# A change to a kernel

A Trainium2 kernel in raw Bass. Each change is traced through the code before it is run; then its result is given, and at the end why.

## The inputs

From the reference program:

~~~python
D_MODEL = 1024
BATCH = 1
SEQ = 1024
DEPTH = 1
HEAD_A = 64
N_HEADS_A = 8
C_A = N_HEADS_A * HEAD_A
R_DECAY = 64
R_ICLR = 64
R_VRES = 32
GN_EPS = HEAD_A * 1e-5
C_B = 512
CONV_W = 3
C_C = 512
POOL_WINDOWS = (2, 4, 8, 16)
N_POOL_GROUPS = 4
G_C = C_C // N_POOL_GROUPS
N_BRANCH = 3
BRANCH_W = 512
NORM_EPS = 1e-6
N_RWKV_IN = 4 * C_A + R_DECAY + R_ICLR
N_CONV_IN = 4 * C_B
N_POOL_IN = 2 * C_C
N_GATE_IN = N_BRANCH * D_MODEL
N_IN = N_RWKV_IN + N_CONV_IN + N_POOL_IN + N_GATE_IN
N_META = 16
CHUNK = 64
META_PAD = (-N_META) % CHUNK
N_FGROUPS = 4
FGROUP_DIM = 128
F_WIDTH = N_FGROUPS * FGROUP_DIM
N_HEADS = 8
HEAD_DK = 128
HEAD_DV = 128
QK_WIDTH = N_HEADS * HEAD_DK
V_WIDTH = N_HEADS * HEAD_DV
QKV_WIDTH = 2 * QK_WIDTH + V_WIDTH
CONV_K = 5
SPLIT_SIZES = (F_WIDTH, QKV_WIDTH, V_WIDTH, 4 * N_HEADS, D_MODEL, D_MODEL)
IN_WIDTH = sum(SPLIT_SIZES)
N_GROUPS = 8
EXPERTS_PER_GROUP = 8
N_EXPERTS = N_GROUPS * EXPERTS_PER_GROUP
TOP_K = 2
D_EXPERT = 256
def setup_inputs(seed=0):
    out = dict(first_inputs(seed))
    for name, value in second_inputs(seed + 1).items():
        if name != "x":
            out[name + "_2"] = value
    return out
def setup_inputs(seed=0):
    import zlib
    import numpy as np
    out = dict(_drawn_inputs(seed))
    spreads = {}
    factors = {'rwkv_w_up': 8.0,
     'rwkv_a0': 3.107,
     'rwkv_gn_b': 4.422,
     'a_log_bwd_2': 2.744,
     'out_norm_g_2': 3.628,
     'b_router_group_2': 17.89,
     'b_router_expert_2': 23.167}
    for name, (base, spread) in spreads.items():
        noise = np.random.default_rng([zlib.crc32(name.encode()), seed]).standard_normal(out[name].shape)
        drawn = base * np.exp(spread * noise) if base else spread * noise
        out[name] = jnp.asarray(drawn.astype(out[name].dtype))
    for name, factor in factors.items():
        out[name] = (out[name] * factor).astype(out[name].dtype)
    return out
~~~

## The kernel

This version passes the check below. Parts that the changes do not touch are left out, as marked.

~~~python
from contextlib import ExitStack, nullcontext
import numpy as np
import concourse.bass as bass
from concourse import mybir
F32 = mybir.dt.float32
I32 = mybir.dt.int32
F32R = mybir.dt.float32r
ALU = mybir.AluOpType
ACT = mybir.ActivationFunctionType
AX = mybir.AxisListType
ds = bass.ds
P = 128
# ... lines 13 to 19 left out
CT = C_BR // P
# ... lines 21 to 26 left out
GATE_AT = POOL_AT + N_POOL_IN
RC = 64
# ... lines 29 to 42 left out
HD = 2 * HEADS
# ... lines 44 to 49 left out
BT = 64
# ... lines 51 to 71 left out
class Plan:
    def __init__(self, sem, keys):
        self.sem, self.keys, self.n = sem, keys, len(keys)
        self.value = {k: i + 2 for i, k in enumerate(keys)}
# ... lines 76 to 89 left out
class Beside:
    def __init__(self, program):
        self.program = program
        self.place = next(program)
    def upto(self, place):
        while self.place is not None and self.place <= place:
            self.place = next(self.program, None)
# ... lines 97 to 112 left out
class Projection:
    def __init__(self, nc, ctx, name, kept, n_tok, w, dst):
# ... lines 115 to 128 left out
        self.next = 0
# ... lines 130 to 139 left out
class Stretch:
    def __init__(self, stream, turns, *ranges):
# ... lines 142 to 149 left out
        self.base = stream.next
        stream.next += turns * self.per
    def bank_in(self, st):
        bank = st.ps("tile_bank", [P, 2, len(self.pcs), 512])
# ... lines 154 to 163 left out
    def load(self, sp, i, u, width=P, column=None):
        s = self.place(u)
        sp.wait_ge(self.w_split, self.number(i, u) + 1)
        at = self.column_of(i, u, width) if column is None else slice(column, column + width)
        sp.dma_start(self.w_sb[:, s, :, 0:width], self.w[:, :, at]).then_inc(self.w_ld[s], 16)
# ... lines 169 to 176 left out
    def product(self, pe, i, u, width=P, between=None):
        s = self.place(u)
        pe.wait_ge(self.w_split, self.number(i, u) + 3)
        pe.wait_ge(self.evac, self.number(i, u) + 1)
        for n, (a, m) in enumerate(self.pcs):
            for k in range(KT):
                for z, (w_, h_) in enumerate(((self.w_hi, self.h_hi), (self.w_hi, self.h_lo), (self.w_lo, self.h_hi))):
                    last = pe.matmul(self.psum(s, n)[:width, 0:m], w_[:, s, k, 0:width], h_[:, k, a:a + m],
                                     start=(k == 0 and z == 0), stop=(k == KT - 1 and z == 2))
            if between and n < len(self.pcs) - 1:
                between(n)
        last.then_inc(self.mm_done, 1)
    def slices(self, pe, i, u):
# ... lines 190 to 192 left out
        for n, (a, m) in enumerate(self.pcs):
            for k in range(KT):
                for z, (w_, h_) in enumerate(((self.w_hi, self.h_hi), (self.w_hi, self.h_lo), (self.w_lo, self.h_hi))):
# ... lines 196 to 199 left out
                yield
    def share(self, j, turns):
        return range(self.per * j // turns, self.per * (j + 1) // turns)
    def store(self, act, i, u, width=P, func=ACT.Copy):
# ... lines 204 to 206 left out
        for n, (a, m) in enumerate(self.pcs):
# ... lines 208 to 211 left out
    def end_store(self, act):
        for s, q in enumerate(self.stored):
            act.wait_ge(q, 16 * ((self.base + self.turns * self.per + 1 - s) // 2) + 16)
def norm_project(nc, name, src, n_tok, rows, gain, stream, stretches, ident_d, rms_d):
    n_tiles = n_tok // rows
    h_hi, h_lo = stream.h_hi, stream.h_lo
    with ExitStack() as ctx:
# ... lines 219 to 222 left out
        XS, AHEAD = 4, 3
# ... lines 224 to 229 left out
        bank = st.ps("bank", [P, 8, 512])
# ... lines 231 to 241 left out
        for tiles, _, _ in stretches:
# ... lines 243 to 250 left out
        first, first_width, _ = stretches[0]
# ... lines 252 to 319 left out
        def _(pe):
# ... lines 321 to 330 left out
            each_tile(pe, lambda tiles, i, u, width, after: tiles.product(pe, i, u, width))
def conv_branch(nc, pT, conv_w, ybT, tiles):
    with ExitStack() as ctx:
# ... lines 334 to 361 left out
        def _(pe):
            for u in range(tiles.per):
                tiles.product(pe, 0, u)
# ... lines 365 to 406 left out
def pool_branch(nc, pT, pool_w, pool_scale, inv_cnt_d, ycT, tiles):
    with ExitStack() as ctx:
# ... lines 409 to 456 left out
        def _(dve):
# ... lines 458 to 467 left out
            for g, win in enumerate(POOL_WINDOWS):
# ... lines 469 to 472 left out
                while k < win:
# ... lines 474 to 485 left out
        def _(pe):
            for g in range(G):
                for n in range(tiles.per * g // (G - 1), tiles.per * (g + 1) // (G - 1) if g < G - 1 else tiles.per):
                    tiles.product(pe, 0, n)
# ... lines 490 to 496 left out
def rwkv_prepare(nc, pT, prm, blockones_d, chunk_mask_d, ar_d, bk_d, v_d, wc_d, bonus_d, sz_d, tiles):
    columns, mu_lora, w_up, a_up = prm
    with ExitStack() as ctx:
# ... lines 500 to 605 left out
        def _(pe):
            with pe.Fori(0, CT) as j:
                tiles.product(pe, j, 0)
# ... lines 609 to 618 left out
                for u in range(1, 3):
                    tiles.product(pe, j, u)
                for m in range(2):
# ... lines 622 to 625 left out
                    if m == 0:
                        tiles.product(pe, j, 3)
                for u in range(4, tiles.per):
                    tiles.product(pe, j, u)
# ... lines 630 to 687 left out
def rwkv_scan(nc, ar_d, bk_d, v_d, wc_d, masks_d, yT_d, tiles):
    NP = CT
    ROUNDS = 5
    SLOTS = 4
    HERE = NP // 2
    assert tiles.per == RCH and len(tiles.pcs) == 2
    with ExitStack() as ctx:
        st = Stage(nc, ctx, "scan")
        masks = st.sb("masks", [P, 4, RC])
        ar = st.sb("ar", [P, SLOTS, NP, 2, RC])
        bk = st.sb("bk", [P, SLOTS, NP, 2, RC])
        vb = st.sb("v", [P, SLOTS, NP, RC])
        wc = st.sb("wc", [P, NP, RCH])
        S = st.sb("S", [P, 2, NP, RC])
        gb = st.sb("gb", [P, 2, NP, 2, RC])
        gk = st.sb("gk", [P, 2, NP, 2, RC])
        nt0 = st.sb("nt0", [P, NP, RC])
        tok = st.sb("tok", [P, 2, NP, 2, RC])
        vt = st.sb("v_by_tokens", [P, 2, NP, RC])
        gv = st.sb("gv", [P, 2, NP, RC])
        pp = st.sb("p", [P, 2, NP, RC])
        nn = st.sb("powers", [P, 2, NP, 2, RC])
        nti = st.sb("nt_and_one", [P, 2, HERE, RC])
        rhs = st.sb("rhs", [P, NP, RC])
        U = st.sb("U", [P, NP, RC])
        yo = st.sb("y", [P, 2, NP, RC])
        bank = st.ps("bank", [P, 8, 512])
        TILE_B, A_B, B_B, R_B = 0, 2, 4, 6
        tiles.psum = lambda s, n: bank[:, TILE_B + n, :]
        cst = st.sem("consts_loaded")
        ld = st.sems("chunk_loaded", SLOTS)
        zero = st.sem("zeroed")
        stored = st.sems("y_stored")
        rounds = range(1, ROUNDS + 1)
        sides = range(2)
        pairs = (slice(0, HERE), slice(HERE, NP))
        order = [("gb",), ("nT",), ("tok",), ("gk",), ("NT", 1), ("v",), ("NT", 2), ("gv",), ("P", 1)]
        for r in rounds[2:]:
            order += [("NT", r), ("P", r - 1)]
        order += [("P", ROUNDS)]
        on_one_side = (("NT", 1), ("gv",), ("P", ROUNDS))
        pe = Plan(st.sem("pe_straight"), order)
        px = Plan(st.sem("pe_crossed"), [key for key in order if key not in on_one_side])
        dv_keys = []
        for key in order:
            if key[0] in ("gb", "nT", "gk"):
                dv_keys += [(*key, x) for x in sides] + ([("p0",)] if key[0] == "nT" else [])
            elif key[0] == "P" or (key[0] == "NT" and key[1] > 1):
                dv_keys.append(key)
        ac_keys = []
        for key in order:
            if key[0] in ("tok", "v"):
                ac_keys += [(*key, x) for x in sides]
            elif key not in (("gb",), ("nT",), ("gk",), ("P", ROUNDS)):
                ac_keys.append(key)
        dv = Plan(st.sem("dve_prepared"), dv_keys)
        ac = Plan(st.sem("act_prepared"), ac_keys)
        go = Plan(st.sem("pool_prepared"), [("NT", r) for r in rounds[:-1]])
        pr = Plan(st.sem("pe_recurred"), [("rhs",), ("U",), ("dS",), ("Y",)])
        qr = Plan(st.sem("pe_recurred_crossed"), [("rhs",), ("dS",), ("Y",)])
        dr = Plan(st.sem("dve_recurred"), [("rhs", 0), ("rhs", 1), ("sum", 0), ("sum", 1), ("S",), ("Y",)])
        ar_ = Plan(st.sem("act_recurred"), [("U",), ("Y",)])
        block = ctx.enter_context(nc.Block())
        N_LD = 3
        half = [slice(RC * x, RC * x + RC) for x in range(2)]
        heads = [(p, h) for p in range(NP) for h in half]
        away = lambda p, h: h if p < HERE else half[1 - half.index(h)]
        here = lambda p, h: h
        spot_of_powers = lambda r: away if r % 2 else here
        UP_STRICT, UP, LOW_STRICT, EYE = range(4)
        def region(b, at, n, w):
            return bank[:, b, at:at + n * w].rearrange("p (a t) -> p a t", t=w)
        @block.sync
        def _(sp):
            sp.dma_start(masks[:, :, :], masks_d).then_inc(cst, 16)
            sp.dma_start(wc[:, :, :], wc_d.rearrange("(p c) n -> c p n", c=P)).then_inc(cst, 16)
            ar_v = ar_d.rearrange("(p c) n w -> c n p w", c=P)
            bk_v = bk_d.rearrange("(p c) n w -> c n p w", c=P)
            v_v = v_d.rearrange("(p c) (n t) -> c n p t", c=P, t=RC)
            def load(c):
                q = c % SLOTS
                for dst, src in ((ar, ar_v), (bk, bk_v)):
                    sp.dma_start(dst[:, q, :, :, :].rearrange("c p w t -> c p (w t)"),
                                 src[:, c:c + 1, :, :].rearrange("c n p w -> c (n p) w")).then_inc(ld[q], 16)
                sp.dma_start(vb[:, q, :, :], v_v[:, c:c + 1, :, :].rearrange("c n p t -> c (n p) t")).then_inc(ld[q], 16)
            for c in range(SLOTS):
                load(c)
            for c in range(RCH):
                tiles.load(sp, 0, c + 1)
                if c + SLOTS < RCH:
                    pr.wait_turn(sp, c + 1)
                    qr.wait_turn(sp, c + 1)
                    load(c + SLOTS)
        @block.tensor
        def _(t):
            for plan in (pe, px, pr, qr):
                plan.begin(t)
            t.wait_ge(cst, 32)
# ... lines 786 to 801 stand in the diff
                x = key[0]
                a = lambda w: (lambda h, p: ar[h, q, p, w, :])
                b = lambda w: (lambda h, p: bk[h, q, p, w, :])
                both = lambda h, p: ar[h, q, p, :, :].rearrange("c w t -> c (w t)")
                eye = lambda h, p: masks[h, EYE, :]
                if x == "gb":
                    t.wait_ge(ld[q], 16 * N_LD * (c // SLOTS) + 16 * N_LD)
                    if c:
                        ac.wait(t, c - 1, "NT", ROUNDS)
                        dv.wait(t, c - 1, "NT", ROUNDS)
                    last, last_x = products(A_B, 0, 2 * RC, here, away, (b(0), both))
                elif x == "nT":
                    dv.wait_turn(t, c)
                    last, last_x = products(B_B, 0, RC, here, away, (a(0), b(0)))
                elif x == "tok":
                    dv.wait(t, c, "gb", 1)
                    for m in range(2):
                        last, last_x = products(A_B, m * NP * RC // 2, RC, here, away, (b(m), eye))
                elif x == "gk":
                    dv.wait(t, c, "nT", 1)
                    last, last_x = products(B_B, 0, 2 * RC, here, away, (b(1), both))
                elif x == "v":
                    dv.wait(t, c, "gk", 1)
                    last, last_x = products(B_B, 0, RC, here, away, (lambda h, p: vb[h, q, p, :], eye))
                elif x == "gv":
                    ac.wait(t, c, "v", 1)
                    _, last = products(B_B, 0, RC, away, away, (lambda h, p: gk[h, s, p, 0, :], lambda h, p: vt[h, s, p, :]))
                elif x == "NT":
                    r = key[1]
                    o = (r + 1) % 2
                    if r == 1:
                        dv.wait(t, c, "p0")
                        ac.wait(t, c, "tok", 1)
                        n, nt = (lambda h, p: gb[h, s, p, 0, :]), (lambda h, p: nt0[h, p, :])
                        i, to = away, away
                    else:
                        ac.wait(t, c, "NT", r - 1)
                        if r > 2:
# ... lines 840 to 853 stand in the diff
                        dv.wait(t, c, "p0")
                        ac.wait(t, c, "gv")
                    else:
                        dv.wait(t, c, "P", r - 1)
                        ac.wait(t, c, "P", r - 1)
                    ac.wait(t, c, "NT", r)
                    if r < ROUNDS:
                        go.wait(t, c, "NT", r)
                    else:
                        dv.wait(t, c, "NT", r)
                    nt = lambda h, p: nn[h, r % 2, p, 1, :] if p < HERE or r == ROUNDS else nti[h, r % 2, p - HERE, :]
                    i = spot_of_powers(r)
                    to = spot_of_powers(r + 1) if r < ROUNDS else i
                    last, last_x = products(B_B, 0, RC, i, to, (nt, lambda h, p: pp[h, s, p, :]))
                    if r == ROUNDS:
                        last = last_x
                pe.step(last, *key)
                if key not in on_one_side:
                    px.step(last_x, *key)
            def recur(c, x):
                s, q = c % 2, c % SLOTS
                S_ = lambda h, p: S[h, s, p, :]
                U_ = lambda h, p: U[h, p, :]
                a = lambda w: (lambda h, p: ar[h, q, p, w, :])
                tk = lambda m: (lambda h, p: tok[h, s, p, m, :])
                v_ = lambda h, p: vt[h, s, p, :]
                inner = ((U_, lambda h, p: gb[h, s, p, 1, :]), (v_, lambda h, p: gk[h, s, p, 1, :]))
                if x == "rhs":
                    dr.wait_turn(t, c)
                    ar_.wait_turn(t, c)
                    last, last_x = products(R_B, 0, RC, here, away, (a(0), S_))
                elif x == "U":
                    dv.wait(t, c, "P", ROUNDS)
                    dr.wait(t, c, "rhs", 1)
                    _, last = products(R_B, 0, RC, away, away, (lambda h, p: pp[h, s, p, :], lambda h, p: rhs[h, p, :]))
                elif x == "dS":
                    ar_.wait(t, c, "U")
                    last, last_x = products(R_B, 0, RC, away, here, (tk(0), U_), (tk(1), v_))
# ... lines 892 to 902 stand in the diff
            for key in order[:-1]:
                prepare(0, key)
            recur(0, "rhs")
            prepare(0, order[-1])
            for c in range(RCH):
                slices = tiles.slices(t, 0, c)
                more = iter(order if c + 1 < RCH else ())
                def upto(*key):
                    for k in more:
                        prepare(c + 1, k)
                        if k == key:
                            return
                def fill(n):
                    for _ in range(n):
                        next(slices, None)
                upto("gb")
                fill(1)
                recur(c, "U")
                upto("nT")
                fill(1)
                recur(c, "dS")
                upto("tok")
                fill(1)
                upto("gk")
                recur(c, "Y")
                fill(1)
                upto("NT", 1)
                fill(1)
                upto("v")
                for r in rounds[1:]:
                    upto("NT", r)
                    fill(1)
                    upto("P", r - 1)
                    fill(2 if r > 2 else 1)
                fill(2)
                if c + 1 < RCH:
                    recur(c + 1, "rhs")
                upto("P", ROUNDS)
                fill(16)
        @block.vector
        def _(v):
            dv.begin(v)
            dr.begin(v)
            v.memset(S[:, 0, :, :], 0.0).then_inc(zero, 1)
            v.wait_ge(cst, 32)
            spread = lambda m, n: masks[:, m, :].unsqueeze(1).broadcast_to([P, n, RC])
            ups = masks[:, UP_STRICT:UP + 1, :].rearrange("c w t -> c (w t)").unsqueeze(1).broadcast_to([P, HERE, P])
            def prepare(c, key):
                s = c % 2
                x, *w = key
                if x in ("gb", "gk"):
                    z, = w
                    b, g = (A_B, gb) if x == "gb" else (B_B, gk)
                    if key == ("gb", 0) and c >= 2:
                        pr.wait_turn(v, c - 1)
                        qr.wait_turn(v, c - 1)
                    (px if z else pe).wait(v, c, x)
                    dv.step(v.tensor_tensor(g[:, s, pairs[z], :, :].rearrange("c p w t -> c p (w t)"), region(b + z, 0, HERE, 2 * RC), ups, ALU.mult), *key)
                elif x == "nT":
                    z, = w
                    (px if z else pe).wait(v, c, x)
                    dv.step(v.tensor_tensor(nt0[:, pairs[z], :], region(B_B + z, 0, HERE, RC), spread(LOW_STRICT, HERE), ALU.mult), *key)
                elif x == "p0":
                    dv.wait(v, c, "gb", 1)
                    dv.step(v.tensor_tensor(pp[:, s, :, :], gb[:, s, :, 0, :], spread(EYE, NP), ALU.add), x)
                elif x == "NT":
                    r, = w
                    px.wait(v, c, *key)
                    if r > 2:
                        go.wait(v, c, "NT", r - 2)
                    if r < ROUNDS:
                        to, of = nn[:, r % 2, pairs[1], :, :].rearrange("p a x t -> p (a x t)"), bank[:, A_B + 1, 0:2 * HERE * RC]
                    else:
                        to, of = nn[:, r % 2, pairs[1], 1, :], region(A_B + 1, 0, HERE, RC)
                    dv.step(v.tensor_copy(to, of), *key)
                else:
                    r, = w
                    some = pairs[0] if r < ROUNDS else slice(0, NP)
                    pe.wait(v, c, *key)
                    dv.step(v.tensor_tensor(pp[:, s, some, :], pp[:, s, some, :], region(B_B, 0, some.stop, RC), ALU.add), *key)
            def recur(c, x):
                s = c % 2
                if x == "rhs":
                    ac.wait(v, c, "gv")
                    for z, done in enumerate((pr, qr)):
                        done.wait(v, c, "rhs")
                        dr.step(v.tensor_tensor(rhs[:, pairs[z], :], region(R_B + z, 0, HERE, RC), gv[:, s, pairs[z], :], ALU.add), "rhs", z)
                elif x == "dS":
                    for z, done in enumerate((pr, qr)):
                        done.wait(v, c, "dS")
                        dr.step(v.tensor_tensor(S[:, 1 - s, pairs[z], :], S[:, s, pairs[z], :], region(R_B + z, 0, HERE, RC), ALU.add), "sum", z)
                    dr.wait(v, c, "sum", 1)
                    dr.step(v.tensor_tensor(S[:, 1 - s, :, :], S[:, 1 - s, :, :], wc[:, :, c:c + 1].broadcast_to([P, NP, RC]), ALU.mult), "S")
                else:
                    ar_.wait(v, c, "Y")
                    qr.wait(v, c, "Y")
                    dr.step(v.tensor_tensor(yo[:, s, pairs[1], :], yo[:, s, pairs[1], :], region(R_B + 1, 0, HERE, RC), ALU.add), "Y")
# ... lines 1000 to 1022 left out
        def _(a):
# ... lines 1024 to 1027 left out
            def prepare(c, key):
                s = c % 2
                x, *w = key
                if x == "tok":
# ... lines 1032 to 1036 left out
                    ac.step(a.activation(tok[:, s, pairs[z], :, :].rearrange("p a m t -> p m a t"),
                                         bank[:, A_B + z, 0:2 * HERE * RC].rearrange("p (m a t) -> p m a t", m=2, t=RC), ACT.Copy), *key)
                elif x == "v":
                    z, = w
                    (px if z else pe).wait(a, c, x)
                    ac.step(a.activation(vt[:, s, pairs[z], :], region(B_B + z, 0, HERE, RC), ACT.Copy), *key)
                elif x == "gv":
                    pe.wait(a, c, x)
                    ac.step(a.activation(gv[:, s, :, :], region(B_B, 0, NP, RC), ACT.Copy), x)
                elif x == "NT":
                    r, = w
                    pe.wait(a, c, *key)
                    if r == 1:
                        go.wait_turn(a, c)
                        to, of = nn[:, 1, :, :, :].rearrange("p a x t -> p (a x t)"), bank[:, A_B, 0:2 * NP * RC]
                    elif r < ROUNDS:
                        to, of = nn[:, r % 2, pairs[0], :, :].rearrange("p a x t -> p (a x t)"), bank[:, A_B, 0:2 * HERE * RC]
                    else:
                        to, of = nn[:, r % 2, pairs[0], 1, :], region(A_B, 0, HERE, RC)
                    ac.step(a.activation(to, of, ACT.Copy), *key)
                else:
                    px.wait(a, c, *key)
                    ac.step(a.activation(pp[:, s, pairs[1], :], region(B_B + 1, 0, HERE, RC), ACT.Copy), *key)
# ... lines 1060 to 1065 left out
            for c in range(RCH):
# ... lines 1067 to 1073 left out
                ar_.step(a.activation(U[:, :, :], region(R_B, 0, NP, RC), ACT.Copy), "U")
# ... lines 1075 to 1078 left out
                ar_.step(a.activation(yo[:, c % 2, :, :], region(R_B, 0, NP, RC), ACT.Copy), "Y")
# ... lines 1080 to 1086 left out
        def _(g):
            go.begin(g)
            g.wait_ge(cst, 32)
            for c in range(RCH):
                for r in rounds[:-1]:
# ... lines 1092 to 1099 left out
                    go.step(g.tensor_tensor(nti[:, r % 2, :, :], nn[:, r % 2, pairs[1], 1, :],
                                            masks[:, EYE, :].unsqueeze(1).broadcast_to([P, HERE, RC]), ALU.add), "NT", r)
def rwkv_finish(nc, yT_d, bonus_d, sz_d, gn_w, gn_b, blockmean_d, gn_eps_d, yaT, tiles):
    with ExitStack() as ctx:
# ... lines 1104 to 1145 left out
        def _(pe):
# ... lines 1147 to 1161 left out
            tiles.product(pe, 0, 0)
# ... lines 1163 to 1166 left out
            tiles.product(pe, 0, 1)
# ... lines 1168 to 1231 left out
def gate_merge_out(nc, name, n_tok, rows, branches, gates, w_out, post_gain, resid_in, resid_out, neghalf_d, copy=None, router=None):
# ... lines 1233 to 1237 left out
    with ExitStack() as ctx:
# ... lines 1239 to 1266 left out
        gain = st.sb("gain", [P, D]) if post_gain is not None else None
        if router:
            assert post_gain is None and max(kts) == KT and n_tok >= D
# ... lines 1270 to 1298 left out
        bank = st.ps("bank", [P, 8, 512])
# ... lines 1300 to 1350 left out
        def units(eng, step, first=True, opened=None, behind_first=None, spare=None):
            last = KT // 2 - 1
            for n in range(NB):
# ... lines 1354 to 1367 left out
                ks = list(beside_branch[n])
# ... lines 1369 to 1376 left out
        def _(sp):
# ... lines 1378 to 1384 left out
            def load_consts():
                if copy:
                    sp.dma_start(*copy).then_inc(copied, 16)
                if post_gain is not None:
# ... lines 1389 to 1413 left out
        def _(pe):
            pe.sem_inc(prod, 2)
            def multiply(unit, behind):
# ... lines 1417 to 1420 left out
                for c, (a, w) in enumerate(pcs):
                    for k in range(kts[n]):
                        for z, (w_, y_) in enumerate(((wb_hi, y_hi), (wb_hi, y_lo), (wb_lo, y_hi))):
# ... lines 1424 to 1428 left out
            def out_product(i, s):
                pe.wait_ge(staged, 2 * i + s + 3)
                pe.wait_ge(o_rdy, 2 * i + s + 1)
                for c in range(2):
                    for k in range(KT):
                        if c == 0:
                            wait_w_out(pe, k + 1)
                        for z, (m_, w_) in enumerate(((stg_hi, wo_hi), (stg_hi, wo_lo), (stg_lo, wo_hi))):
# ... lines 1437 to 1480 left out
        def _(act):
# ... lines 1482 to 1533 left out
            if not router:
                with act.Fori(0, turns) as i:
                    for s in range(2):
                        if post_gain is not None:
# ... lines 1538 to 1558 left out
        def _(pool):
# ... lines 1560 to 1571 left out
            if post_gain is not None:
# ... lines 1573 to 1585 left out
        def _(dve):
# ... lines 1587 to 1590 left out
            def split_unit(n, i, s):
                at = number(n, i, s)
                k = kts[n]
                dve.wait_ge(wb_ld[s], pair_loads(n, i))
                dve.wait_ge(prod, at + 1)
                dve.tensor_copy(wb_hi[:, s, 0:k, :], wb[:, s, 0:k, :]).then_inc(wb_hi_rdy, 1)
                dve.wait_ge(wb_hi_rdy, at + 1)
                dve.tensor_tensor(wb_lo[:, s, 0:k, :], wb[:, s, 0:k, :], wb_hi[:, s, 0:k, :].bitcast(F32), ALU.subtract).then_inc(wb_split, 1)
            def gate_unit(unit, behind):
                n, i, s = unit
                at = number(*unit)
                if behind:
                    split_unit(*behind)
                dve.wait_ge(prod, at + 3)
                dve.wait_ge(sig, at + 1)
                total = lambda a, w: mT[:, ds(2 * i + s, 1), a:a + w].rearrange("p a t -> p (a t)")
                for q, (a, w) in enumerate(pcs):
                    ins = dve.tensor_tensor(tmp[:, a:a + w] if n else total(a, w), gate[:, s, a:a + w], bank[:, 4 * s + q, 0:w], ALU.mult)
                ins.then_inc(used, 1)
                if n:
                    dve.wait_ge(used, at + 3)
# ... lines 1612 to 1638 left out
            def stage(i, s):
                at = mT[:, :, ds(i * (2 * rows) + s * rows, rows)]
                dve.tensor_copy(stg_hi[:, s, :, :], at).then_inc(stg_hi_rdy, 1)
                dve.wait_ge(stg_hi_rdy, 2 * i + s + 1)
                dve.tensor_tensor(stg_lo[:, s, :, :], at, stg_hi[:, s, :, :].bitcast(F32), ALU.subtract).then_inc(staged, 1)
# ... lines 1644 to 1647 left out
            if post_gain is not None:
                dve.wait_ge(gain_ld, 16)
            def finish(i, s):
# ... lines 1651 to 1653 left out
                if post_gain is None:
# ... lines 1655 to 1709 left out
def heads_qkv(nc, p2T, taps_d, ones_d, eps_d, qT_d, kT_d, vT_d, tiles):
    with ExitStack() as ctx:
# ... lines 1712 to 1730 left out
        bank = st.ps("bank", [P, 2, 512])
# ... lines 1732 to 1795 left out
        def _(t):
            pp.begin(t)
            t.wait_ge(ones_rdy, 1)
            with t.Fori(0, HEADS // PER) as g:
                for u in range(PER):
# ... lines 1801 to 1812 left out
                    for n in range(TPH - 1):
                        tiles.product(t, g, TPH * u + n)
                    head_sums((0, 1))
                    tiles.product(t, g, TPH * u + TPH - 1, between=lambda c: head_sums((2 * c + 2, 2 * c + 3)))
# ... lines 1817 to 1830 left out
        def _(a_):
# ... lines 1832 to 1834 left out
            def roots(h):
                for j, (q, c) in enumerate(sums):
# ... lines 1837 to 1870 left out
def fourier_and_decays(nc, p2T, chan_d, fold_d, yfT, alog_d, dtb_d, dirs_d, chunk_mask_d, ident_d, gc_d, tot_d, etot_d, sc_d):
    with ExitStack() as ctx:
# ... lines 1873 to 1902 left out
        bank = st.ps("bank", [P, 8, 512])
# ... lines 1904 to 1960 left out
        def _(t):
# ... lines 1962 to 1985 left out
            for g in range(G):
# ... lines 1987 to 1989 left out
                if g == 1:
                    t.wait_ge(ld, 16 * 9)
                    for n, (src, q) in enumerate(((gc, (dv, 9)), (b, (ac, 1)))):
                        t.wait_ge(*q)
                        for c in range(NCH):
                            at = n * (NCH * HD) + c * HD
                            last = t.transpose(bank[:ROWS, D_B, at:at + HD], src[:, c * ROWS:(c + 1) * ROWS], ident[:HD, :HD])
# ... lines 1997 to 2107 left out
def delta_scan(nc, p2T, qT_d, kT_d, vT_d, gc_d, etot_d, sc_d, dmask_d, strict_d, ident_d, eye_d, gout_d, ydT):
    R, N, H = ROWS, LEN, HEADS
    CA = 64
    ROUNDS = 5
# ... lines 2112 to 2114 left out
    with ExitStack() as ctx:
# ... lines 2116 to 2140 left out
        S = st.sb("S", [P, 2, 2, P])
# ... lines 2142 to 2150 left out
        bank = st.ps("bank", [P, 8, 512])
        U_B, DS_B, O_B, NT_B, P_B, A_B = 0, 1, 2, (3, 4), (5, 6), 7
# ... lines 2153 to 2177 left out
        a_place = {("v", 0): 2, ("v", 1): 3, ("v", 2): 4, ("k", 0): 5, ("k", 1): 6, ("k", 2): 7,
                   ("diff", 0): 2, ("clamp", 0): 3, ("diff", 1): 4, ("clamp", 1): 5,
                   **{key: 11 + i for i, key in enumerate(FILLS)}, **{("T", u): 18 + u for u in range(TU)}}
        d_place = {"square": 1, "ms": 2, "rstd": 2, ("y", 0): 8, ("y", 1): 9, ("y", 2): 10}
        pe_order = [("n", f) for f in range(NF)]
        for i, w in enumerate(powers):
# ... lines 2184 to 2222 left out
        def slot(w, g):
            return bank[:, A_B, 0:GROUPS[g][1] * w].rearrange("p (c w) -> p c w", w=w)
        def cs(g):
            return slice(GROUPS[g][0], GROUPS[g][0] + GROUPS[g][1])
        def chunks(g):
            return enumerate(range(GROUPS[g][0], GROUPS[g][0] + GROUPS[g][1]))
# ... lines 2229 to 2307 left out
        def _(t):
# ... lines 2309 to 2312 left out
            def prepare(h):
                s = h % 3
                for x, src in (("v", vT[:, :]), ("k", kT[:, s, :])):
                    for g in range(NG):
                        yield a_place[x, g]
# ... lines 2318 to 2325 left out
                        for j, c in chunks(g):
                            last = t.transpose(bank[:R, A_B, j * P:(j + 1) * P], src[:, tk(c)], ident[:, :])
                        pa.step(last, x, g)
                for i, (x, g) in enumerate(FILLS):
                    yield a_place[x, g]
# ... lines 2331 to 2337 left out
                    for j, c in chunks(g):
                        last = t.matmul(bank[:R, A_B, j * R:(j + 1) * R], src[:, tk(c)], kT[:, s, tk(c)], start=True, stop=True)
                    pa.step(last, x, g)
                for u in range(TU):
                    yield a_place["T", u]
# ... lines 2343 to 2346 left out
                    for j, (d, c) in enumerate(t_mats(u)):
                        last = t.transpose(bank[:R, A_B, j * R:(j + 1) * R], dd[:, d, c, :], ident[:R, :R])
                    pa.step(last, "T", u)
            def invert(h):
                s = h % 2
                nt = lambda r, d, c, p: nt0[p, s, d, c, p] if r == 0 else nn[p, r % 2, d * NCH + c, 1, :]
                n = lambda r, d, c, p: nn[p, r % 2, d * NCH + c, 0, :]
                other = lambda p: part[1 - part.index(p)]
                def straight(b, at, lhsT, rhs):
                    for p in part:
                        last = t.matmul(bank[p, b, at * CA:(at + 1) * CA], lhsT(p), rhs(p), start=True, stop=True)
                    return last
                def crossed(b, at, lhsT, rhs):
                    for p in part:
                        last = t.matmul(bank[other(p), b, at * CA:(at + 1) * CA], lhsT(p), rhs(p), start=True, stop=True)
                    return last
                eye_of = lambda p: ident[p, p]
                for f in range(NF):
                    yield b_place["n", f]
# ... lines 2366 to 2371 left out
                    for j in range(len(fill[f])):
                        d, c = fill[f][j]
                        last = straight(fill_bank[f], j, lambda p: nt(0, d, c, p), eye_of)
                        if f < 2 and j < len(cross[f]):
                            last_x = crossed((NT_B[1], P_B[1])[f], j, lambda p: nt(0, 1, cross[f][j], p), eye_of)
                    pb.step(last, "n", f)
                    if f < 2:
                        px.step(last_x, "n", f)
                def product(i):
                    r, u = powers[i]
                    yield b_place["P", r, u]
                    ab.wait(t, h, "NT", r, u)
                    gx.wait(t, h, "nti", r, u)
                    if i:
                        vb.wait(t, h, "P", *powers[i - 1])
                        vx.wait(t, h, "P", *powers[i - 1])
                    if r == 1:
                        gb.wait(t, h, "pc", 2 if u == NU - 1 else 0)
                    for j, c in enumerate(unit(u)):
                        last = straight(P_B[0], j, lambda p: nt(r, 0, c, p), lambda p: pc[p, c, :])
                        last_x = crossed(P_B[1], j, lambda p: nti[p, c, :], lambda p: pc[p, NCH + c, :])
                    pb.step(last, "P", r, u)
                    px.step(last_x, "P", r, u)
                for i, (r, u) in enumerate(powers):
                    yield b_place["NT", r, u]
# ... lines 2397 to 2402 left out
                    for j, c in enumerate(unit(u)):
                        if r < ROUNDS:
                            straight(NT_B[0], 2 * j, lambda p: nt(r - 1, 0, c, p), lambda p: n(r - 1, 0, c, p))
                            crossed(NT_B[1], 2 * j, lambda p: nt(r - 1, 1, c, p), lambda p: n(r - 1, 1, c, p))
                        at = 2 * j + 1 if r < ROUNDS else j
                        last = straight(NT_B[0], at, lambda p: n(r - 1, 0, c, p), lambda p: nt(r - 1, 0, c, p))
                        last_x = crossed(NT_B[1], at, lambda p: n(r - 1, 1, c, p), lambda p: nt(r - 1, 1, c, p))
                    pb.step(last, "NT", r, u)
                    px.step(last_x, "NT", r, u)
                    if i:
                        yield from product(i - 1)
                yield from product(len(powers) - 1)
                for g in halves:
                    yield b_place["pt", g]
                    vb.wait(t, h, "P", *powers[-1])
                    vx.wait(t, h, "P", *powers[-1])
                    for j, c in enumerate(hc(g)):
# ... lines 2420 to 2423 left out
                for g in halves:
                    yield b_place["ym", g]
                    for j, c in enumerate(hc(g)):
                        for d in dirs:
                            to, of = part[d], part[1 - d]
                            last = t.matmul(bank[to, P_B[g], j * CA:(j + 1) * CA], nt0[of, s, d, c, to], pc[of, d * NCH + c, :], start=True, stop=True)
                    px.step(last, "ym", g)
                for g in halves:
                    yield b_place["w", g]
                    ab.wait(t, h, "pt", g)
                    vb.wait(t, h, "ym", g)
                    for j, c in enumerate(hc(g)):
# ... lines 2436 to 2477 left out
            def finish(h):
                for g in range(NG):
                    yield d_place["y", g]
# ... lines 2481 to 2489 left out
                    for j, c in chunks(g):
                        last = t.transpose(bank[:, A_B, j * R:(j + 1) * R], o[:, h % 2, c, :], ident[:R, :R])
# ... lines 2492 to 2494 left out
        def _(v):
# ... lines 2496 to 2501 left out
            def prepare(h):
                s = h % 2
                for d in dirs:
                    yield a_place["diff", d]
# ... lines 2506 to 2511 left out
                    yield a_place["clamp", d]
# ... lines 2513 to 2515 left out
                for x, g in FILLS:
                    yield a_place[x, g]
                    for d in dirs:
                        to = nt0[:R, s, d, cs(g), 0:R] if x == "kk" else dd[:, d, cs(g), :]
                        ga.wait(v, h, "strict", d)
                        pa.wait(v, h, x, g)
                        va.step(v.tensor_tensor(to, to, slot(R, g)[:R], ALU.mult), x, g, d)
            def invert(h):
                s, s4 = h % 2, h % 4
                wide = lambda k: eye[:, :].unsqueeze(1).broadcast_to([P, k, CA])
                for z in range(2):
                    yield b_place["n", z]
# ... lines 2528 to 2533 left out
                for r, u in powers:
                    yield b_place["P", r, u]
# ... lines 2536 to 2542 left out
                for g in halves:
                    yield b_place["ym", g]
                    px.wait(v, h, "ym", g)
                    vb.step(v.tensor_copy(ym[:, hs(g), :], blocks(P_B[g], NCH // 2)), "ym", g)
                for g in halves:
                    yield b_place["w", g]
                    if h >= 2:
                        pr.wait_turn(v, h - 1)
                    for d in dirs:
                        to, of = rows[d], rows[1 - d]
                        w = of.stop - of.start
                        pb.wait(v, h, "w", g)
                        vb.step(v.tensor_tensor(pp[to, s, d, hs(g), of], blocks(NT_B[g], NCH // 2)[to, :, 0:w],
                                                sc[to, s4, d, BETA, hs(g)].unsqueeze(2).broadcast_to([to.stop - to.start, NCH // 2, w]), ALU.mult),
# ... lines 2557 to 2606 left out
            def finish(h):
                yield d_place["ms"]
# ... lines 2609 to 2611 left out
                for g in range(NG):
                    yield d_place["y", g]
# ... lines 2614 to 2616 left out
                    vd.step(v.scalar_tensor_tensor(zT[:, a:a + w], bank[:, A_B, 0:w], gout[:, 0:1], zT[:, a:a + w], ALU.mult, ALU.mult), "y", g)
            windows(prepare, invert, recur, finish)
        @block.scalar
        def _(a_):
            for plan in (aa, ab, ax, ar, ad):
                plan.begin(a_)
            def prepare(h):
# ... lines 2624 to 2633 left out
                yield a_place["v", 0]
                by_tokens("v", 0)
                yield a_place["v", 1]
                by_tokens("v", 1)
                yield a_place["clamp", 0]
                exp(0)
                yield a_place["v", 2]
                by_tokens("v", 2)
                yield a_place["k", 0]
                by_tokens("k", 0)
                yield a_place["clamp", 1]
                exp(1)
                yield a_place["k", 1]
                by_tokens("k", 1)
                yield a_place["k", 2]
                by_tokens("k", 2)
                for u in range(TU):
                    yield a_place["T", u]
                    pa.wait(a_, h, "T", u)
                    aa.step(a_.activation(qkT[:, s, :, :, :].rearrange("r d c t -> r (d c) t")[:, 4 * u:4 * u + 4, :],
                                          bank[:R, A_B, 0:4 * R].rearrange("p (c w) -> p c w", w=R), ACT.Copy), "T", u)
            def invert(h):
                for f in range(NF):
                    yield b_place["n", f]
                    pb.wait(a_, h, "n", f)
                    if f < 2:
                        to = nn[:, 0, f * NCH:f * NCH + 8, 0, :]
                        src = blocks(fill_bank[f], 8)
                    else:
                        to = nn[:, 0, :, 0, :].rearrange("p (d c) w -> p c d w", d=2)[:, 8:NCH, :, :]
                        src = bank[:, fill_bank[f], 0:4 * CA].rearrange("p (c d w) -> p c d w", d=2, w=CA)
                    ab.step(a_.activation(to, src, ACT.Copy), "n", f)
                for r, u in powers:
                    yield b_place["NT", r, u]
# ... lines 2668 to 2675 left out
                for g in halves:
                    yield b_place["pt", g]
# ... lines 2678 to 2710 left out
            def finish(h):
                yield d_place["square"]
# ... lines 2713 to 2716 left out
        def _(g_):
# ... lines 2718 to 2722 left out
            def prepare(h):
                s = h % 2
                for d in dirs:
                    yield a_place["clamp", d]
# ... lines 2727 to 2734 left out
            def invert(h):
                s, s4 = h % 2, h % 4
                for f in (0, 2):
                    yield b_place["n", f]
# ... lines 2739 to 2745 left out
                for r, u in powers:
                    yield b_place["NT", r, u]
# ... lines 2748 to 2750 left out
                for d in dirs:
                    yield b_place["P", ROUNDS, NU - 1]
# ... lines 2753 to 2760 left out
            def finish(h):
                yield d_place["rstd"]
# ... lines 2763 to 2768 left out
def expert_blocks(nc, lg, cst_d, hn_d, wg_d, wu_d, wd_d, weight_d, y_d, resid2, gain_d, out):
    with ExitStack() as ctx:
        st = Stage(nc, ctx, "ex")
        R, NT = ROWS, NCH
        half = NT // 2
# ... lines 2774 to 2777 left out
        WS = TURN
        XS = PT
# ... lines 2780 to 2785 left out
        before = st.sb("before", [P, P])
# ... lines 2787 to 2815 left out
        bank = st.ps("bank", [P, 8, 512])
# ... lines 2817 to 2880 left out
        at = {"shifted": 6, "picked": 21, "gap": 22}
        def in_use(eng, i, q):
            return eng.If(i * PT + q < pairs[eng])
        def done(i, b, before=0):
            return i * TURN + (b + 1 + before)
        def pair(i, q, before=0):
# ... lines 2887 to 2896 left out
        def _(sp):
            for dst, src in loads_:
                sp.dma_start(dst, src).then_inc(cst, 16)
            def load_gate_up(e, ws):
                for n, w_d in enumerate((wg_d, wu_d)):
# ... lines 2902 to 2912 left out
            def load_weights(i, q):
                e = [sp.value_load(table[0:1, ds(i * TURN + b, 1)], min_val=0, max_val=N_EXP - 1) for b in (2 * q, 2 * q + 1)]
                for u, b in enumerate((2 * q, 2 * q + 1)):
                    sp.wait_ge(gu_done, done(i, b))
                    load_gate_up(e[u], b % WS)
                for u, b in enumerate((2 * q, 2 * q + 1)):
# ... lines 2919 to 2985 left out
        def _(t):
# ... lines 2987 to 2991 left out
            t.wait_ge(dv, at["picked"])
            for n, m in enumerate((before, ones)):
                for u in range(2):
                    last = t.matmul(bank[:R, PRE_B + 2 * n + u, 0:half * N_EXP], m[:R, :R],
                                    ew[:, 1, u * half:(u + 1) * half, :].rearrange("r t e -> r (t e)"), start=True, stop=True)
# ... lines 2997 to 3014 left out
            def gate_up(i, b):
                s, at, ws = (b // 2) % XS, (b % 2) * BT, b % WS
# ... lines 3017 to 3020 left out
                for k in range(KT):
                    for m in range(M):
                        last = t.matmul(bank[m * BT:(m + 1) * BT, GU_B + b % 2, 0:2 * P], xT[:, s, k, at:at + BT],
# ... lines 3024 to 3052 left out
        def _(a):
            a.sem_inc(y_rdy, 2)
            c = Steps(a, ac)
            a.wait_ge(dv, at["shifted"])
            c.then(a.activation(gw[:, 0, :, :], gw[:, 0, :, :], ACT.Exp))
            a.wait_ge(dv, at["gap"])
# ... lines 3059 to 3077 left out
        def _(v):
# ... lines 3079 to 3098 left out
            assert c.n == at["shifted"]
# ... lines 3100 to 3104 left out
            for j, m in enumerate((M1, M2)):
# ... lines 3106 to 3114 left out
            assert (c.n - 1, c.n) == (at["picked"], at["gap"]), c.n
            c.then(v.memset(base[:, 0, :], 0.0))
            v.wait_ge(pre_done, 1)
            for t in range(NT):
                c.then(v.tensor_tensor(base[:, t + 1, :], base[:, t, :],
                                       bank[:R, PRE_B + 2 + t // half, (t % half) * N_EXP:(t % half + 1) * N_EXP], ALU.add))
# ... lines 3121 to 3126 left out
            for u in range(2):
                th = slice(u * half, (u + 1) * half)
                last = v.tensor_tensor(elm[:, th, :], base[:, th, :],
                                       bank[:R, PRE_B + u, 0:half * N_EXP].rearrange("r (t e) -> r t e", e=N_EXP), ALU.add)
# ... lines 3131 to 3227 left out
def constants():
    t = np.arange(P)
    one = np.ones((P, P))
# ... lines 3231 to 3239 left out
    c = {
# ... lines 3241 to 3250 left out
        "ones": one,
# ... lines 3252 to 3266 left out
def laid_out(a):
    mu = a["mu_shift"][0]
    per_channel = [a[k][0].reshape(-1) for k in ("rwkv_w0", "rwkv_a0", "rwkv_k_k", "rwkv_k_a", "rwkv_r_k")]
    return {
# ... lines 3271 to 3274 left out
        "rwkv_columns": np.ascontiguousarray(np.stack(per_channel + list(mu[:4 * C_BR].reshape(4, C_BR)), axis=1)),
# ... lines 3276 to 3281 left out
def build(nc, t, c, out):
# ... lines 3283 to 3297 left out
    with ExitStack() as kept_ctx:
# ... lines 3299 to 3306 left out
        at = GATE_AT
        def some(n):
            nonlocal at
            at += n * P
            return stream.stretch(1, (at - n * P, n))
        conv_branch(nc, pT, t["conv_taps_cols"], ybT, some(3))
        pool_branch(nc, pT, t["pool_w"][0], t["pool_scale_cols"], c["inv_cnt"], ycT, some(3))
        rwkv_scan(nc, ar_d, bk_d, v_d, wc_d, c["chunk_masks"], yT_d, some(RCH))
        rwkv_finish(nc, yT_d, bonus_d, sz_d, t["gn_w_cols"], t["gn_b_cols"], c["blockmean"], c["gn_eps"], yaT, some(2))
        assert at == N_IN
    gates = [pT[GATE_AT + n * D:GATE_AT + (n + 1) * D, :] for n in range(3)]
    wb = t["w_branch"][0]
    gate_merge_out(nc, "mix1", SEQ, P, [(wb[n], y) for n, y in enumerate((yaT, ybT, ycT))], gates,
# ... lines 3320 to 3367 left out
~~~

## The check

Each version is built for the chip and then run in the instruction-level simulator with its race detector on. The run must end, and the outputs must be finite and agree with the reference within bounds. A version can fail by a data race, a semaphore race, a deadlock, NaN or inf, wrong values, a read of memory that it has not written, or a refusal by the build. The simulator fills memory that was never written with NaN and refuses most reads of bytes that still belong to an earlier tile.

## Change 1, to the kernel above

~~~diff
--- before.py
+++ after.py
@@ -786,16 +786,25 @@
             t.wait_ge(zero, 1)
             def product(b, at, pitch, p, i, o, *operands, w=None):
                 x, a = (0, p) if i(p, half[0]) == o(p, half[0]) and p >= HERE else (p // HERE, p % HERE)
-                for h in half:
-                    out = bank[o(p, h), b + x, at + a * pitch:at + a * pitch + (w or pitch)]
-                    for n, (lhsT, rhs_) in enumerate(operands):
+                for n, (lhsT, rhs_) in enumerate(operands):
+                    for h in half:
+                        out = bank[o(p, h), b + x, at + a * pitch:at + a * pitch + (w or pitch)]
                         last = t.matmul(out, lhsT(i(p, h), p), rhs_(i(p, h), p), start=(n == 0), stop=(n == len(operands) - 1))
-                return last
+                    yield last
+            def together(*some):
+                lasts = [None] * len(some)
+                going = list(enumerate(some))
+                while going:
+                    for k, one in list(going):
+                        last = next(one, None)
+                        if last is None:
+                            going.remove((k, one))
+                        else:
+                            lasts[k] = last
+                return lasts
             def products(b, at, w, i, o, *operands):
-                for p in range(NP):
-                    last = product(b, at, w, p, i, o, *operands)
-                    if p == HERE - 1:
-                        straight = last
+                for p in range(HERE):
+                    straight, last = together(*[product(b, at, w, m, i, o, *operands) for m in (p, p + HERE)])
                 return straight, last
             def prepare(c, key):
                 s, q = c % 2, c % SLOTS
@@ -840,14 +849,15 @@
                             dv.wait(t, c, "NT", r - 1)
                         n, nt = (lambda h, p: nn[h, o, p, 0, :]), (lambda h, p: nn[h, o, p, 1, :])
                         i, to = spot_of_powers(r - 1), spot_of_powers(r)
-                    for p in range(NP):
+                    for p in range(HERE):
+                        two = (p, p + HERE)
                         if r < ROUNDS:
-                            product(A_B, 0, 2 * RC, p, i, to, (nt, n), w=RC)
-                            last_x = product(A_B, RC, 2 * RC, p, i, to, (n, nt), w=RC)
+                            together(*[product(A_B, 0, 2 * RC, m, i, to, (nt, n), w=RC) for m in two])
+                            last, last_x = together(*[product(A_B, RC, 2 * RC, m, i, to, (n, nt), w=RC) for m in two])
                         else:
-                            last_x = product(A_B, 0, RC, p, i, to, (n, nt))
-                        if p == HERE - 1 or r == 1:
-                            last = last_x
+                            last, last_x = together(*[product(A_B, 0, RC, m, i, to, (n, nt)) for m in two])
+                    if r == 1:
+                        last = last_x
                 else:
                     r = key[1]
                     if r == 1:
@@ -892,11 +902,8 @@
                 else:
                     dr.wait(t, c, "sum", 1)
                     for p in range(HERE):
-                        product(R_B, 0, RC, p, here, here, (S_, a(1)), *inner)
-                    for p in range(HERE, NP):
-                        last = product(R_B, 0, RC, p, here, here, (S_, a(1)))
-                    for p in range(HERE, NP):
-                        last_x = product(R_B, 0, RC, p, away, here, *inner)
+                        _, last_x = together(product(R_B, 0, RC, p, here, here, (S_, a(1)), *inner), product(R_B, 0, RC, p + HERE, away, here, *inner))
+                    _, last = together(*[product(R_B, 0, RC, p, here, here, (S_, a(1))) for p in range(HERE, NP)])
                 pr.step(last, x)
                 if x != "U":
                     qr.step(last_x, x)
~~~

### Trace

1. The hunks in order.
 - Hunk 1: `product` becomes a generator with operands outside and halves inside, yielding once per operand. `together` is new and steps several generators in turn. `products` now pairs p with p + HERE and returns (straight, last) from the final pair. It touches banks A_B..A_B+1, B_B..B_B+1, R_B..R_B+1 and the instructions that carry `pe`, `px`, `pr`, `qr`.
 - Hunk 2: the "NT" products are paired the same way; `last = last_x` is kept for r == 1.
 - Hunk 3: recur "Y" pairs the straight three-operand product of p with the crossed two-operand product of p + HERE. The state products of p = HERE..NP-1 follow. The instruction for `qr` now comes before the one for `pr`.

2. Does every generator get run to its end? `together` enumerates the generators, calls `next(one, None)`, and stores each non-None result. In Y with 3 and 2 operands: round 1 issues A0, B0; round 2 A1, B1; round 3 A2, and B is exhausted and removed while the loop walks a copy, `list(going)`; round 4 removes A. `lasts` is then [A2, B1]. `going.remove((k, one))` matches by index and identity. The printed callers of `product` are `products`, the NT branch and Y, and all go through `together`. No generator is left unstepped.

3. Do lazily run bodies capture wrong names? The arguments p or m, b, at, w, i, o are bound at the call. The operand lambdas take (h, p) as parameters, and their closures (q, s, r, o) are fixed for the call. `out` is rebuilt per h inside the operand loop. Shapes and addresses are therefore those of the old code.

4. Which bank does each member of a pair write? With HERE = NP // 2 and CT = 512 / 128 = 4, the pairs are (0, 2) and (1, 3). `x, a = (0, p) if i(p, half[0]) == o(p, half[0]) and p >= HERE else (p // HERE, p % HERE)`. For here→away (gb, nT, tok, gk, v, rhs, NT 3, NT 5, P 2, P 4), p = 0, 1 go to bank b, and p = 2, 3 have i ≠ o and go to bank b+1 at a = 0, 1. For away→away (gv, U, NT 1, P 5), all four go to bank b at a = 0..3. The widest is NT 1: pitch 128, columns 0..511, exactly one bank.

5. Can interleaving break an accumulation group? The Trainium skill's PSUM page says that a start matmul clears the written bits of the whole bank on the quadrants it writes, so two open groups in one bank × quadrant lose a partial sum. The multi-operand callers are dS and Y.
 - Within one product, the two halves are now both open in one bank, but `o(p, h)` gives partitions 0-63 and 64-127, so their quadrants are disjoint.
 - dS, pair (0, 2): away→here puts p = 0 in R_B and p = 2 in R_B+1. Issue is tk0 to R_B, tk0 to R_B+1, tk1 to R_B, tk1 to R_B+1. No second group opens in either bank before the first closes. Pair (1, 3) starts afterwards; its start clears bits over finished columns and leaves their data.
 - Y, pair (0, 2): here→here with p = 0 is bank R_B, three operands; away→here with p = 2 is R_B+1, two operands. These are disjoint too. After pair (1, 3), the state products of p = 2, 3 satisfy i == o and p >= HERE, so they land in R_B at a = 2, 3, one operand each, start and stop together. Columns 0, 1 are complete by then.
 Where both members do share a bank (gv, U, NT 1, P 5, the state products), every group is one matmul, opened and closed at once. The hazard closes on the bank formula of step 4.

6. Do two row tiles ever write one bank × quadrant? Each bank with x = 0 takes straight products (input half equals output half), and each x = 1 bank takes only crossed ones. In R_B, rows 0-63 always write partitions 0-63; in R_B+1 they always write 64-127. Y's crossed products are in R_B+1 and its state products are straight in R_B. A quadrant of a bank meets one row tile only, so the closer spacing of straight and crossed matmuls makes no collision.

7. Do the signalling matmuls still cover what readers read? TensorE matmuls complete in program order, by the skill's tensor engine page.
 - `products`: the straight value is from p = 1, after p = 0's straight matmuls; the other is from p = 3, the very last issued. One-sided callers take the second: gv and U by `_, last`, P ROUNDS by `last = last_x`.
 - tok runs twice (m = 0, 1), and the m = 1 instructions follow both banks' m = 0 writes.
 - NT r = 2: the first `together` writes (nt, n), the second (n, nt). `last` is p = 1's second block and `last_x` p = 3's. r = 5 has one block, here→away, so crossed. r = 1 is all in A_B and takes `last_x`.
 - Y: `_, last` is the state product of p = 3, the last write to R_B; `last_x` is the p = 3 crossed product, the last write to R_B+1. Both are right for their banks.
 Except on one-sided keys, which step only one plan, the two instructions are distinct, so none gets an extra increment.

8. In Y the order of the two signals has reversed: formerly a `qr` wait also implied the `pr` writes. Does a consumer lean on that? The sync engine calls both `pr.wait_turn(sp, c + 1)` and `qr.wait_turn(sp, c + 1)` before refilling ar, bk and v. VectorE does the same before gb at c >= 2. VectorE's Y waits `ar_.wait(v, c, "Y")` and `qr.wait(v, c, "Y")`, then reads only R_B+1 from PSUM. ScalarE's waits before tok (1032 to 1036) and before its Y copy (1075 to 1078) are left out. Nothing printed shows a reader using `qr` alone for R_B, `S` or `U`, so no failure follows here.

9. Do operands exist at their new, earlier issue? In Y, inner reads U, gb, gk and vt; U was awaited by dS through `ar_.wait(t, c, "U")`, and gb and gk by the prepare chain in PE order. `dr.wait(t, dr…)` reads in the code as `dr.wait(t, c, "sum", 1)`; it stands before every Y matmul and frees both R_B and R_B+1, since sum 0 and sum 1 read them. S[s] is not rewritten during Y(c): VectorE's sums for c write S[1-s], and those for c+1 wait on dS(c+1), issued after Y(c). For rhs, `dr.wait_turn` and `ar_.wait_turn` precede both banks. In prepare, every wait precedes the first product, so an earlier crossed matmul passes no wait.

10. Is a deadlock possible? No wait is added, removed or placed between the two signals, and each plan is still stepped once per key, in the same sequence. The counts are therefore unchanged for trip 0, a middle trip and the last chunk.

11. Weighing. No fault was found. The riskiest new thing is the interleaving of multi-operand groups in dS and Y. It closes on the `x, a = ...` line, which puts the members in R_B and R_B+1 while the halves take separate quadrants. The residual risk is the unseen ScalarE waits beside the reversed `pr`/`qr` order. The forecast is a pass.

Verdict before the run: it passes the check (chance of passing: 90 in 100).

### Result

The version passed the check.

## Why change 1 passed

A near version failed with a data race:

~~~text
PsumBankConflict: PSUM bank conflict (core 0): Activation READ(scan_bank_ps) and the earlier PE WRITE(scan_bank_ps) both use PSUM bank 6, partitions 0-31, and nothing orders them: the earlier instruction is PE instruction #2632 and engine Activation is only synchronized with PE instructions through #2631.
Prior Instruction I-2468 :  PE Matmult out=[dt.float32@scan_bank_ps_set+3200:[[4096, 64], [1, 64]]] in=[dt.float32@scan_ar_sb_set+320:[[2048, 64], [1, 64]], dt.float32@scan_S_sb_set+128:[[512, 64], [1, 64]]] start_tensor_calc=True stop_tensor_calc=True tile_size=(64, 64) tile_position=(0, 0) 
[cut]
~~~

From that version to this one:

~~~diff
--- before.py
+++ after.py
@@ -904,5 +904,5 @@
                     for p in range(HERE):
                         _, last_x = together(product(R_B, 0, RC, p, here, here, (S_, a(1)), *inner), product(R_B, 0, RC, p + HERE, away, here, *inner))
-                    last, _ = together(*[product(R_B, 0, RC, p, here, here, (S_, a(1))) for p in (NP - 1, HERE)])
+                    _, last = together(*[product(R_B, 0, RC, p, here, here, (S_, a(1))) for p in range(HERE, NP)])
                 pr.step(last, x)
                 if x != "U":
~~~

The easiest place to break is the end of recur "Y". There `pr.step(last, x)` announces bank `R_B` as complete, so `last` must be the last matmul issued into that bank. `together` issues its members in argument order, and matmuls start and complete in program order (the Trainium skill, tensor engine page). `_, last = together(*[... for p in range(HERE, NP)])` issues p = 2, then p = 3, and keeps p = 3's last matmul. This covers all of `R_B`.

The near version called `together` over `(NP - 1, HERE)` and kept the first result. It signalled on p = 3 while p = 2 was issued afterwards. The message fits: the write at offset +3200 is 6 × 512 + 2 × 64, which is bank 6, a = 2. Its operands are `scan_ar` +320 (2 × 128 + 64) and `scan_S` +128 (2 × 64), both p = 2. Tile position (0, 0) marks its first half, PE instruction #2632. Activation was synchronized only through #2631, likely p = 3's last matmul. The reader is likely the `yo` copy of `region(R_B, 0, NP, RC)`.

Accumulation groups stay whole because `x, a = ...` puts the paired multi-operand members of dS and Y in different banks, and the two halves write separate quadrants; the state products of p = 2 and p = 3 share `R_B`, but each of their groups is a single matmul.

On a chip. No chip run of this version is shown, and a pass in the simulator leaves that open.

The trace in hindsight. Step 7 decided it: "`_, last` is the state product of p = 3, the last write to R_B", which is exactly what the near version lost. Step 5 closes the accumulation risk and step 6 the row-tile risk. Both recount correctly from the `x, a` line.

One false quote is in step 9: "`dr.wait(t, dr…)`" is not in the code. The only such line in Y is `dr.wait(t, c, "sum", 1)`, which the step then gives, and its conclusion stands.

Step 8 left open the ScalarE waits before tok and before the Y copy, which are not printed. The pass settles that doubt for the simulator, and the near run's message shows Activation synchronized with PE up to the signalled instruction.

To carry over. When matmuls sharing a PSUM bank are reordered or interleaved, check that the instruction carrying the completion signal is still the last one issued into that bank, or a later matmul, counting the order in which a helper steps its generators against the result it returns.
